# A change to a kernel

A Trainium2 kernel in Tile for eight cores. Each change is traced through the code before it is run; then its result is given, and at the end why.

## The inputs

From the reference program:

~~~python
D_MODEL = 1024
BATCH = 1
SEQ = 2048
DEPTH = 1
CHUNK = 64
Q_BLOCK = 128
EPS = 1e-6
SB_HEADS = 8
SB_HEAD_DIM = 64
SB_WIDTH = SB_HEADS * SB_HEAD_DIM
MLA_HEADS = 8
MLA_NOPE_DIM = 64
MLA_ROPE_DIM = 32
MLA_V_DIM = 64
MLA_Q_LORA = 384
MLA_KV_LORA = 256
MLA_QK_DIM = MLA_NOPE_DIM + MLA_ROPE_DIM
MLA_WIDTH = MLA_HEADS * MLA_V_DIM
ROPE_THETA = 10000.0
N_BRANCH = 2
IN_SPLIT_SIZES = (SB_WIDTH, SB_WIDTH, SB_WIDTH, SB_WIDTH,
                  MLA_Q_LORA, MLA_KV_LORA, MLA_ROPE_DIM, MLA_WIDTH,
                  N_BRANCH * D_MODEL)
IN_COLS = sum(IN_SPLIT_SIZES)
kernel_name = "hybrid_stickbreaking_mla_gated_block"
_drawn_inputs = setup_float32
def setup_float32(seed: int = 0) -> dict:
    key = jax.random.key(0)
    ks = jax.random.split(key, 16)
    f32 = jnp.float32
    def nrm(k, shape, fan_in):
        return jax.random.normal(k, shape, f32) * (fan_in ** -0.5)
    def gain(k, n):
        return 1.0 + 0.01 * jax.random.normal(k, (DEPTH, n), f32)
    return {
        "x": jax.random.normal(ks[0], (BATCH, SEQ, D_MODEL), f32),
        "norm_in_g": gain(ks[1], D_MODEL),
        "w_in": nrm(ks[2], (DEPTH, D_MODEL, IN_COLS), D_MODEL),
        "b_gate": 0.1 * jax.random.normal(ks[3], (DEPTH, N_BRANCH * D_MODEL), f32),
        "q_norm_g": gain(ks[4], MLA_Q_LORA),
        "w_q_up": nrm(ks[5], (DEPTH, MLA_Q_LORA, MLA_HEADS * MLA_QK_DIM), MLA_Q_LORA),
        "kv_norm_g": gain(ks[6], MLA_KV_LORA),
        "w_kv_up": nrm(ks[7], (DEPTH, MLA_KV_LORA, MLA_HEADS * (MLA_NOPE_DIM + MLA_V_DIM)), MLA_KV_LORA),
        "w_o_sb": nrm(ks[8], (DEPTH, SB_WIDTH, D_MODEL), SB_WIDTH),
        "w_o_mla": nrm(ks[9], (DEPTH, MLA_WIDTH, D_MODEL), MLA_WIDTH),
        "w_out": nrm(ks[10], (DEPTH, D_MODEL, D_MODEL), D_MODEL),
        "norm_f_g": 1.0 + 0.01 * jax.random.normal(ks[11], (D_MODEL,), f32),
    }
def setup_float32(seed=0):
    import zlib
    import numpy as np
    out = dict(_drawn_inputs(seed))
    spreads = {}
    factors = {'norm_in_g': 8.0, 'b_gate': 7.292, 'q_norm_g': 8.0, 'kv_norm_g': 8.0, 'norm_f_g': 5.653}
    for name, (base, spread) in spreads.items():
        noise = np.random.default_rng([zlib.crc32(name.encode()), seed]).standard_normal(out[name].shape)
        drawn = base * np.exp(spread * noise) if base else spread * noise
        out[name] = __import__('jax').numpy.asarray(drawn.astype(out[name].dtype))
    for name, factor in factors.items():
        out[name] = (out[name] * factor).astype(out[name].dtype)
    return out
def setup_inputs():
    return {k: jnp.asarray(v).astype(jnp.bfloat16) for k, v in setup_float32(0).items()}
~~~

## The kernel

This version passes the check below. Parts that the changes do not touch are left out, as marked.

~~~python
import numpy as np
import ml_dtypes
import concourse.bass as bass
from concourse import mybir
F32 = mybir.dt.float32
BF = mybir.dt.bfloat16
HF = mybir.dt.float16
ALU = mybir.AluOpType
AF = mybir.ActivationFunctionType
AX = mybir.AxisListType
GROUPS = [list(range(8))]
EPS = 1e-6
# ... lines 13 to 15 left out
def _rope_table():
    half = 16
# ... lines 18 to 23 left out
        for hh in range(4):
# ... lines 25 to 43 left out
    c[127, 1216:1344] = 1.0
    c[:, 768:896] = NEG
    c[64:128, 896:960] = NEG
    return c.astype(ml_dtypes.bfloat16)
def kernel(tc, ins, outs):
    nc = tc.nc
    out = outs[0]
    x = ins["x"]
# ... lines 52 to 60 stand in the diff
                    incs.append(cc.remote_dma_broadcast_einops(o, i, remote_sem=s, rearrange="R p S f -> S p R f"))
                else:
                    incs.append(cc.remote_dma_broadcast_einops(o, i, remote_sem=s, repeat="R p f -> S p R f"))
            for (o, i, kind), s, n in zip(pairs, cc.sems, incs):
                cc.wait_inc(s, n, acquire=[o])
    def after(ins_, dep):
        tc.add_manual_dep(ins_.ins, dep.ins.name, mybir.DependencyInfo(mybir.DependencyClass.Sync, mybir.DependencyReason.DATA), reason="queue order of the loads")
    ps = tc.psum_pool(name="ps", bufs=1)
    P = tc.sbuf_pool(name="pers", bufs=1)
    man = tc.manual_schedule(engines={ET.PE, ET.Activation, ET.DVE, ET.SP, ET.Pool})
    with ps as ps, P as P, man:
        def zt(name="z"):
            return ps.tile([128, 1024], F32, name=name, tag="z", bufs=3)
        def split(z, a):
            return z[:].rearrange("p (a b) -> p a b", a=a)
        cst = P.tile([128, 1344], BF, name="cst")
        ident = cst[:, 0:128]
        tri1 = cst[:, 256:384]
        tri2 = cst[:, 128:384]
        mask_m1 = cst[:, 384:448]
# ... lines 81 to 85 left out
        last = cst[:, 1216:1344]
        identh = P.tile([128, 128], HF, name="identh")
        zeros = P.tile([128, 1], F32, name="zeros")
        nhalf = P.tile([128, 1], F32, name="nhalf")
        x_sb = P.tile([128, 2, 1024], BF, name="x_sb")
        xT = P.tile([128, 8, 256], HF, name="xT")
        vecT = P.tile([128, 32], F32, name="vecT")
        gfb = P.tile([128, 1024], BF, name="gfb")
# ... lines 94 to 97 left out
        nM = P.tile([97, 2, 2048], HF, name="nM")
        vaug = P.tile([128, 16, 65], HF, name="vaug")
        gsig = P.tile([128, 16, 256], HF, name="gsig")
        silug = P.tile([128, 8, 256], HF, name="silug")
        wgr = P.tile([128, 8, 8, 2, 64], BF, name="wgr", tag="wgr", bufs=1)
# ... lines 103 to 110 left out
        L = {3: P.tile([128, 16, 512], HF, name="L3", tag="L3", bufs=1)}
        def qcols(tile, lo, hi, Q, c0):
            return tile[lo:hi, Q * 512 + c0:(Q + 1) * 512]
        def soft(Q, pr):
            c0 = 256 if pr == 2 * Q + 1 else 0
            diag = pr >= 2 * Q
            z = zt("zs")
            for i, (kk, qq, lo) in enumerate(((nKQ, nQK, 0), (nQK, nKQ, 64))):
                kt = 2 * pr + i
                nc.tensor.matmul(z[:, i * 512 + c0:(i + 1) * 512], kk[lo:lo + 64, kt * 128:(kt + 1) * 128], qcols(qq, lo, lo + 64, Q, c0), start=True, stop=not diag)
            if diag:
                nc.tensor.matmul(z[:, c0:c0 + 128], ident, tri1, start=False, stop=True)
                nc.tensor.matmul(z[:, 512 + c0:768 + c0], ident, tri2, start=False, stop=True)
            nc.scalar.activation(L[Q][:, 2 * pr:2 * pr + 2, c0:512], split(z, 2)[:, :, c0:512], AF.Softplus)
        soft_list = [(Q, pr) for Q in (3, 2, 1, 0) for pr in range(2 * Q + 1, -1, -1)]
        def softs(n):
            for _ in range(n):
# ... lines 128 to 144 stand in the diff
                carry[Q, kt] = None
            elif kt == nk - 2:
                carry[Q, kt] = (Lq[:, nk - 1, 256:512], 256)
            else:
                s = P.tile([128, 512], HF, name="s", tag="s", bufs=14)
                if kt == nk - 3:
                    nc.vector.memset(s[:, 0:256], 0.0)
                    nc.vector.tensor_tensor(s[:, 256:512], Lq[:, nk - 1, 256:512], Lq[:, nk - 2, 256:512], ALU.add)
                else:
                    nc.vector.tensor_tensor(s[:], carry[Q, kt + 1][0], Lq[:, kt + 1, :], ALU.add)
                carry[Q, kt] = (s[:], 0)
        order = [(Q, kt) for Q in (3, 2, 1, 0) for kt in range(4 * Q + 3, -1, -1)]
        done = [0]
        def soft_ready(Q, kt):
            return all((Q, pr) not in soft_list for pr in range((kt + 1) // 2, 2 * Q + 2))
        def more(n, lim):
            for _ in range(n):
# ... lines 162 to 173 stand in the diff
            wc = S.tile([128, 8, 672], BF, name="wc", tag="wc", bufs=1)
# ... lines 175 to 189 stand in the diff
            nc.sync.dma_start(out=wc[:], in_=win_v[:, :, 2048:2720])
            nc.sync.dma_start(out=wqu[:], in_=ins["w_q_up"][0].rearrange("(k p) c -> p k c", p=128))
            nc.sync.dma_start(out=wkvu[:], in_=ins["w_kv_up"][0].rearrange("(k p) c -> p k c", p=128))
            nc.sync.dma_start(out=wv[:], in_=win_v[:, :, 1024:1536])
# ... lines 194 to 204 stand in the diff
                nc.vector.tensor_scalar(st[:, 2 + t:3 + t], st[:, t:t + 1], 1.0 / 1024, EPS, ALU.mult, ALU.add)
                nc.scalar.activation(st[:, 2 + t:3 + t], st[:, 2 + t:3 + t], AF.Abs_reciprocal_sqrt)
                nc.vector.tensor_scalar(dg[:, t, :], identh[:], st[:, 2 + t:3 + t], None, ALU.mult)
                hp = zt("hp")
                hps.append(hp)
                for k in range(8):
                    nc.tensor.matmul(hp[:, k * 128:(k + 1) * 128], x_sb[:, t, k * 128:(k + 1) * 128], dg[:, t, :], start=True, stop=True)
            for t in range(2):
                ts_ = slice(t * 128, (t + 1) * 128)
# ... lines 214 to 224 stand in the diff
                for e in range(2):
                    nc.scalar.mul(dv[:, 0:2, e, :], zz[e * 64:e * 64 + 64, 0:2], scale)
                for e in range(2):
                    last = nc.vector.tensor_scalar_mul(dv[:, 2:4, e, :], zz[e * 64:e * 64 + 64, 2:4], scale)
                return last
            sQK = S.tile([128, 8, 256], HF, name="sQK")
            for i in range(2):
                z = zt()
                for e in range(4):
                    c0 = (i * 4 + e) * 128
                    for k in range(8):
                        nc.tensor.matmul(z[:, e * 256:(e + 1) * 256], wqk[:, k, c0:c0 + 128], xT[:, k, :], start=(k == 0), stop=(k == 7))
                qk_done = heads(z, sQK[i * 64:(i + 1) * 64], slice(0, 256), 0.125 if i == 0 else 1.0)
            rQK = S.tile([128, 8, 256], HF, name="rQK")
            rKQ = S.tile([128, 8, 256], HF, name="rKQ")
            a2a([(rQK[:], sQK[:], "a2a"), (rKQ[0:64], sQK[64:128], "a2a"), (rKQ[64:128], sQK[0:64], "a2a")])
            wg = S.tile([128, 8, 1024], BF, name="wg", tag="wqk", bufs=1)
            for i in range(2):
                d = nc.sync.dma_start(out=wg[:, :, i * 512:(i + 1) * 512], in_=win_v[:, :, (1536, 2720)[i]:(2048, 3232)[i]])
# ... lines 244 to 249 stand in the diff
            nc.vector.tensor_copy(wkr[:, :, 48:64], wc[:, :, 640:656])
            wqr = S.tile([128, 3, 2, 8, 32], BF, name="wqr")
            wqu_v = wqu[:].rearrange("p k (h e) -> p k h e", e=96)
            wqn = S.tile([128, 3, 8, 64], BF, name="wqn")
            wkn = S.tile([128, 2, 8, 64], BF, name="wkn")
            wkv_v = wkvu[:].rearrange("p k (h e) -> p k h e", e=128)
            for j in range(3):
# ... lines 257 to 266 left out
            for j in (0, 1, 2, 5, 3, 4):
                for k in range(8):
                    lw = wkr[:, k, :] if j == 5 else wc[:, k, j * 128:(j + 1) * 128]
                    nc.tensor.matmul(dsts[j], lw, xT[:, k, :], start=(k == 0), stop=(k == 7))
                if j == 2:
                    nc.scalar.activation(sq[:, 0:3, :], latA[:, 0:768].rearrange("p (a b) -> p a b", a=3), AF.Square)
            nc.scalar.activation(sq[:, 3:5, :], latB[:, 0:512].rearrange("p (a b) -> p a b", a=2), AF.Square)
            sM = S.tile([96, 8, 512], HF, name="sM", tag="sM", bufs=1)
            kt1 = S.tile([32, 256], F32, name="kt1")
            kt2 = S.tile([32, 256], F32, name="kt2")
            nc.vector.tensor_tensor(kt1[:], latA[0:32, 768:1024], rope[0:32, 0, :], ALU.mult)
            nc.vector.tensor_tensor(kt2[:], latA[32:64, 768:1024], rope[32:64, 1, :], ALU.mult)
# ... lines 279 to 290 stand in the diff
                    nc.tensor.matmul(zv[t][:], xT[:, k, t * 128:(t + 1) * 128], wv[:, k, :], start=(k == 0), stop=(k == 7))
                if t == 0:
                    for b, js in ((0, (0, 1, 2)), (1, (3, 4))):
                        for i, j in enumerate(js):
                            nc.tensor.matmul(latB[:, 512 + b * 256:768 + b * 256], ones[:], sq[:, j, :], start=(i == 0), stop=(i == len(js) - 1))
            cn = S.tile([128, 5, 256], HF, name="cn")
            inv = S.tile([128, 2, 256], F32, name="inv")
            nc.vector.tensor_scalar(inv[:, 0, :], latB[:, 512:768], 384.0 * EPS, None, ALU.add)
            nc.vector.tensor_scalar(inv[:, 1, :], latB[:, 768:1024], 256.0 * EPS, None, ALU.add)
            nc.scalar.activation(inv[:], inv[:], AF.Abs_reciprocal_sqrt)
            for j in range(5):
# ... lines 302 to 310 stand in the diff
                    for j in range(3):
                        o = (v * 2 + q4) * 256
                        nc.tensor.matmul(z[:, o:o + 256], wqr[:, j, v, q4 * 4:q4 * 4 + 4, :], cn[:, j, :], start=(j == 0), stop=(j == 2))
            r1 = S.tile([128, 2, 256], F32, name="r1")
            r2 = S.tile([128, 2, 256], F32, name="r2")
            zz = split(z, 4)
# ... lines 317 to 373 stand in the diff
            def gate_tanh(i):
                if i >= 4:
                    sl = silug[:, (i - 4) * 4:(i - 3) * 4, :]
                    th = S.tile([128, 4, 256], HF, name="th", tag="th", bufs=1)
                    nc.scalar.activation(th[:], sl, AF.Tanh, scale=0.5)
                    nc.vector.scalar_tensor_tensor(sl, th[:], 1.0, sl, ALU.add, ALU.mult)
                else:
                    sl = gsig[:, i * 4:i * 4 + 4, :]
                    nc.scalar.activation(sl, sl, AF.Tanh, scale=0.5)
# ... lines 383 to 392 left out
            def sb_z(Q, pr):
                c0 = 256 if pr == 2 * Q + 1 else 0
                z = zt("zb")
                for i in (1, 0):
                    kt = 2 * pr + i
                    b = i * 512
                    ca = carry[Q, kt]
                    nc.tensor.matmul(z[:, b + c0:b + 512], negU, L[Q][:, kt, c0:512], start=True, stop=ca is None)
                    if ca is not None:
                        nc.tensor.matmul(z[:, b + ca[1]:b + 512], negI, ca[0], start=False, stop=True)
                w = S.tile([128, 2, 512], HF, name="w", tag="w", bufs=3)
                nc.scalar.activation(w[:, :, c0:512], split(z, 2)[:, :, c0:512], AF.Exp)
                return w
            def sb_pv(Q, pr, w):
                if Q not in pvs:
                    pvs[Q] = ps.tile([128, 512], F32, name="pvs", tag="pvs", bufs=1)[:, 0:256].rearrange("p (a b) -> p a b", a=4)
                for i in (1, 0):
                    kt = 2 * pr + i
                    for j in range(max(0, kt - 4 * Q), 4):
                        nc.tensor.matmul(pvs[Q][:, j, :], w[:, i, j * 128:(j + 1) * 128], dV[:, kt, :], start=(kt == 4 * Q + 3 and j == 3), stop=False)
                        if kt == 0:
                            jt = 4 * Q + j
                            nc.tensor.matmul(pvs[Q][:, j, :], last, vN[:, jt, :], start=False, stop=(j == 3))
            def mla_z(Q, pr):
                c0 = 256 if pr == 2 * Q + 1 else 0
                diag = pr >= 2 * Q
                z = zt("zm")
                for i in range(2):
                    kt = 2 * pr + i
                    b = i * 512
                    t2 = kt // 8
                    nc.tensor.matmul(z[:, b + c0:b + 512], nM[:, 1, kt * 128:(kt + 1) * 128], nM[:, 0, Q * 512 + c0:(Q + 1) * 512], start=True, stop=not diag)
                    if diag:
                        o = b + c0
                        m = cst[:, 768:960] if i else mask_m2
                        nc.tensor.matmul(z[:, o:o + 64 + 128 * i], ident, m, start=False, stop=True)
                p = S.tile([128, 2, 512], BF, name="p", tag="p", bufs=3)
                nc.scalar.activation(p[:, :, c0:512], split(z, 2)[:, :, c0:512], AF.Exp)
                return p
            def mla_pv(Q, pr, p):
                if Q not in pvm:
                    pvm[Q] = ps.tile([128, 512], F32, name="pvm", tag="pvm", bufs=1)[:, 0:260].rearrange("p (a b) -> p a b", a=4)
                for i in range(2):
                    kt = 2 * pr + i
# ... lines 437 to 597 stand in the diff
~~~

## The check

Each version is built for the chip and then run in the instruction-level simulator with its race detector on. The run must end, and the outputs must be finite and agree with the reference within bounds. A version can fail by a data race, a semaphore race, a deadlock, NaN or inf, wrong values, a read of memory that it has not written, or a refusal by the build. The simulator fills memory that was never written with NaN and refuses most reads of bytes that still belong to an earlier tile. Tile gives a tile its slot at its first write; tiles of one tag take their slots in the order in which the code first writes them, while other ready work may be reordered; a deadlock over slots is found when the kernel is built.

## Change 1, to the kernel above

~~~diff
--- before.py
+++ after.py
@@ -52,9 +52,9 @@
     w_in = ins["w_in"]
     pid = nc.sync.partition_id()
     ET = mybir.EngineType
-    def a2a(pairs):
+    def a2a(pairs, stream=None):
         outs_ = [o for o, _, _ in pairs]
-        with tc.collective(replica_groups=GROUPS, shared_outs=outs_, sems=len(pairs)) as cc:
+        with tc.collective(replica_groups=GROUPS, shared_outs=outs_, sems=len(pairs), stream=stream) as cc:
             incs = []
             for (o, i, kind), s in zip(pairs, cc.sems):
                 if kind == "a2a":
@@ -128,17 +128,16 @@
                 soft(*soft_list.pop(0))
         carry = {}
         def gate(i):
-            z = zt("zg")
-            for e in range(4):
+            def unit(e):
+                z = zt("zg")
                 for k in range(8):
                     lw = wgr[:, k, (i - 4) * 4 + e, :, :] if i >= 4 else wgl[i // 2][:, k, ((i % 2) * 4 + e) * 128:((i % 2) * 4 + e + 1) * 128]
-                    nc.tensor.matmul(z[:, e * 256:(e + 1) * 256], lw, xT[:, k, :], start=(k == 0), stop=(k == 7))
-                yield
-            if i >= 4:
-                nc.vector.tensor_copy(silug[:, (i - 4) * 4:(i - 3) * 4, :], split(z, 4))
-            else:
-                nc.vector.tensor_tensor(gsig[:, i * 4:i * 4 + 4, :], split(z, 4), vecT[:, 8 + i * 4:12 + i * 4].unsqueeze(2).to_broadcast([128, 4, 256]), ALU.add)
-            yield
+                    nc.tensor.matmul(z[:, 0:256], lw, xT[:, k, :], start=(k == 0), stop=(k == 7))
+                if i >= 4:
+                    nc.vector.tensor_copy(silug[:, (i - 4) * 4 + e, :], z[:, 0:256])
+                else:
+                    nc.vector.tensor_scalar(gsig[:, i * 4 + e, :], z[:, 0:256], vecT[:, 8 + i * 4 + e:9 + i * 4 + e], None, ALU.add)
+            return [lambda e=e: unit(e) for e in range(4)]
         def sums(Q, kt):
             Lq, nk = L[Q], 4 * Q + 4
             if kt == nk - 1:
@@ -162,12 +161,13 @@
                 if done[0] < min(lim, len(order)) and soft_ready(*order[done[0]]):
                     sums(*order[done[0]])
                     done[0] += 1
-        def step(g, n=1):
-            for _ in range(n):
-                next(g, None)
-        def drain(g):
-            for _ in g:
-                pass
+        def mix(u, v):
+            keyed = [((i + 0.5) / len(l), j, f) for j, l in enumerate((u, v)) for i, f in enumerate(l)]
+            return [f for _, _, f in sorted(keyed, key=lambda t: t[:2])]
+        def pace(units, slots):
+            for _ in range(-(-len(units) // slots)):
+                if units:
+                    units.pop(0)()
         with tc.sbuf_pool(name="ph1", bufs=1) as S:
             wqk = S.tile([128, 8, 1024], BF, name="wqk", tag="wqk", bufs=1)
             wv = S.tile([128, 8, 512], BF, name="wv", tag="wv", bufs=1)
@@ -175,15 +175,14 @@
             wqu = S.tile([128, 3, 768], BF, name="wqu")
             wkvu = S.tile([128, 2, 1024], BF, name="wkvu")
             rope = S.tile([128, 2, 256], F32, name="rope")
-            vec = S.tile([32, 128], BF, name="vec")
+            vec = S.tile([8, 128], BF, name="vec")
+            vec2 = S.tile([32, 128], BF, name="vec2")
             st = S.tile([128, 8], F32, name="st")
-            for Q in range(4):
-                nc.sync.dma_start(out=x_sb[(Q % 2) * 64:(Q % 2) * 64 + 64, Q // 2, :], in_=x[0, bass.ds(Q * 512 + pid * 64, 64), :])
+            xv = x[0].rearrange("(t h s) d -> h s t d", t=2, h=2)
+            for h in range(2):
+                nc.sync.dma_start(out=x_sb[h * 64:h * 64 + 64], in_=xv[h, bass.ds(pid * 64, 64)])
             nc.scalar.dma_start(out=cst[:], in_=cd[:, :])
             nc.scalar.dma_start(out=vec[0:8, :], in_=ins["norm_in_g"][0].rearrange("(a b) -> a b", b=128))
-            nc.scalar.dma_start(out=vec[8:24, :], in_=ins["b_gate"][0].rearrange("(a b) -> a b", b=128))
-            nc.scalar.dma_start(out=vec[24:27, :], in_=ins["q_norm_g"][0].rearrange("(a b) -> a b", b=128))
-            nc.scalar.dma_start(out=vec[27:29, :], in_=ins["kv_norm_g"][0].rearrange("(a b) -> a b", b=128))
             nc.scalar.activation(st[:, 7:8], nhalf[:], AF.Abs_reciprocal_sqrt)
             for i in range(2):
                 nc.sync.dma_start(out=wqk[:, :, i * 512:(i + 1) * 512], in_=win_v[:, :, i * 512:(i + 1) * 512])
@@ -194,11 +193,12 @@
             nc.sync.dma_start(out=rope[:], in_=rd[bass.ds(pid, 1), :, :, :].rearrange("o p a b -> (o p) a b"))
             sqj = S.tile([128, 2, 1024], BF, name="sqj", tag="sM", bufs=1)
             nc.scalar.activation(sqj[:, 0], x_sb[:, 0, :], AF.Square, accum_out=st[:, 0:1])
+            nc.scalar.dma_start(out=vec2[0:16, :], in_=ins["b_gate"][0].rearrange("(a b) -> a b", b=128))
+            nc.vector.tensor_copy(identh[:], ident)
             nc.vector.scalar_tensor_tensor(sqj[:, 1], x_sb[:, 1, :], 1.0, x_sb[:, 1, :], ALU.mult, ALU.mult, accum_out=st[:, 1:2])
-            nc.vector.tensor_copy(identh[:], ident)
             vp = ps.tile([128, 2048], BF, name="vp", tag="z", bufs=3)
-            nc.tensor.transpose(vp[:, 0:29], vec[0:29, :], cst[0:29, 0:29])
-            nc.vector.tensor_copy(vecT[:, 0:29], vp[:, 0:29])
+            nc.tensor.transpose(vp[:, 0:8], vec[0:8, :], cst[0:8, 0:8])
+            nc.vector.tensor_copy(vecT[:, 0:8], vp[:, 0:8])
             dg = S.tile([128, 2, 128], HF, name="dg")
             hps = []
             for t in range(2):
@@ -214,11 +214,8 @@
                 nc.vector.tensor_tensor(xT[:, 0:4, ts_], split(hps[t], 8)[:, 0:4], vecT[:, 0:4].unsqueeze(2).to_broadcast([128, 4, 128]), ALU.mult)
                 for k in range(4, 8):
                     nc.scalar.activation(xT[:, k, ts_], hps[t][:, k * 128:(k + 1) * 128], AF.Copy, scale=vecT[:, k:k + 1])
-            gsc = S.tile([128, 5], F32, name="gsc")
-            nc.vector.tensor_scalar_mul(gsc[:, 0:3], vecT[:, 24:27], float(np.sqrt(384.0 / 96.0)))
-            nc.vector.tensor_scalar_mul(gsc[:, 3:5], vecT[:, 27:29], 16.0)
-            ones = S.tile([128, 128], BF, name="ones")
-            nc.vector.memset(ones[:], 1.0)
+            nc.scalar.dma_start(out=vec2[16:19, :], in_=ins["q_norm_g"][0].rearrange("(a b) -> a b", b=128))
+            nc.scalar.dma_start(out=vec2[19:21, :], in_=ins["kv_norm_g"][0].rearrange("(a b) -> a b", b=128))
             def heads(z, dst, cols, scale=1.0):
                 zz = split(z, 4)
                 dv = dst[:, :, cols].rearrange("p (a e) f -> p a e f", e=2)
@@ -244,6 +241,14 @@
                 after(d, qk_done)
             d = nc.sync.dma_start(out=wgl[0][:], in_=win_v[:, :, 3232:4256])
             after(d, qk_done)
+            vp = ps.tile([128, 2048], BF, name="vp2", tag="z", bufs=3)
+            nc.tensor.transpose(vp[:, 0:21], vec2[0:21, :], cst[0:21, 0:21])
+            nc.vector.tensor_copy(vecT[:, 8:29], vp[:, 0:21])
+            gsc = S.tile([128, 5], F32, name="gsc")
+            nc.vector.tensor_scalar_mul(gsc[:, 0:3], vecT[:, 24:27], float(np.sqrt(384.0 / 96.0)))
+            nc.vector.tensor_scalar_mul(gsc[:, 3:5], vecT[:, 27:29], 16.0)
+            ones = S.tile([128, 128], BF, name="ones")
+            nc.vector.memset(ones[:], 1.0)
             wkr = S.tile([128, 8, 64], BF, name="wkr")
             nc.vector.tensor_copy(wkr[:, :, 0:32], wc[:, :, 640:672])
             nc.vector.tensor_copy(wkr[:, :, 32:48], wc[:, :, 656:672])
@@ -279,12 +284,14 @@
             nc.vector.tensor_tensor(kt1[:], kt1[:], kt2[:], ALU.add)
             nc.vector.tensor_copy(nQK[:].rearrange("p (q r f) -> p q r f", q=4, r=8), rQK[:].rearrange("p r (q f) -> p q r f", q=4))
             nc.vector.tensor_copy(nKQ[:].rearrange("p (q r f) -> p q r f", q=4, r=8), rKQ[:].rearrange("p r (q f) -> p q r f", q=4))
-            sVV = S.tile([128, 8, 2, 2, 2, 64], HF, name="sVV")
+            sV = [S.tile([128, 8, 2, 2, 64], HF, name=f"sV{b}") for b in range(2)]
             def vrows(z, b, t):
-                nc.scalar.copy(sVV[:, :, b, t, 0, :], z.rearrange("p (a b) -> p a b", a=8))
+                nc.scalar.copy(sV[b][:, :, t, 0, :], z.rearrange("p (a b) -> p a b", a=8))
             def vdup(b):
-                nc.gpsimd.tensor_copy(sVV[0:64, :, b, :, 1, :], sVV[64:128, :, b, :, 0, :])
-                return nc.gpsimd.tensor_copy(sVV[64:128, :, b, :, 1, :], sVV[0:64, :, b, :, 0, :])
+                nc.gpsimd.tensor_copy(sV[b][0:64, :, :, 1, :], sV[b][64:128, :, :, 0, :])
+                nc.gpsimd.tensor_copy(sV[b][64:128, :, :, 1, :], sV[b][0:64, :, :, 0, :])
+            def send(b):
+                return (rVV[:, b], sV[b][:].rearrange("p s t v f -> p s (t v f)"), "a2a")
             zv = [ps.tile([128, 512], F32, name=f"zv{t}", tag=("pvs", "pvm")[t], bufs=1) for t in range(2)]
             for t in range(2):
                 for k in range(8):
@@ -302,9 +309,15 @@
                 nc.vector.scalar_tensor_tensor(cn[:, j, :], dsts[j], gsc[:, j:j + 1], inv[:, 0 if j < 3 else 1, :], ALU.mult, ALU.mult)
             for t in range(2):
                 vrows(zv[t][:], 0, t)
+            nc.gpsimd.tensor_copy(sM[64:96, :, 256:512], kt1[:].unsqueeze(1).to_broadcast([32, 8, 256]))
             vdup(0)
-            softs(2)
-            nc.gpsimd.tensor_copy(sM[64:96, :, 256:512], kt1[:].unsqueeze(1).to_broadcast([32, 8, 256]))
+            z = zt()
+            for t in range(2):
+                for j in range(2):
+                    nc.tensor.matmul(z[:, t * 512:(t + 1) * 512], cn[:, 3 + j, t * 128:(t + 1) * 128], wkv_v[:, j, :, 64:128], start=(j == 0), stop=(j == 1))
+            for t in range(2):
+                vrows(z[:, t * 512:(t + 1) * 512], 1, t)
+            softs(1)
             z = zt()
             for v in range(2):
                 for q4 in range(2):
@@ -317,57 +330,51 @@
             nc.vector.tensor_tensor(r1[:], zz[:, 0:2], rope[:, 0, :].unsqueeze(1).to_broadcast([128, 2, 256]), ALU.mult)
             nc.vector.tensor_tensor(r2[:], zz[:, 2:4], rope[:, 1, :].unsqueeze(1).to_broadcast([128, 2, 256]), ALU.mult)
             for i in range(4):
-                (nc.vector if i < 3 else nc.gpsimd).tensor_tensor(sM[64:96, :, 0:256].rearrange("p (q i) f -> p i q f", i=4)[:, i], r1[i * 32:(i + 1) * 32], r2[i * 32:(i + 1) * 32], ALU.add)
+                nc.vector.tensor_tensor(sM[64:96, :, 0:256].rearrange("p (q i) f -> p i q f", i=4)[:, i], r1[i * 32:(i + 1) * 32], r2[i * 32:(i + 1) * 32], ALU.add)
+            vdup(1)
             softs(1)
             z = zt()
             for e in range(4):
                 for j in range(3):
                     nc.tensor.matmul(z[:, e * 256:(e + 1) * 256], wqn[:, j, e * 2:e * 2 + 2, :], cn[:, j, :], start=(j == 0), stop=(j == 2))
             heads(z, sM[0:64], slice(0, 256))
-            softs(1)
             z = zt()
             for e in range(4):
                 for j in range(2):
                     nc.tensor.matmul(z[:, e * 256:(e + 1) * 256], wkn[:, j, e * 2:e * 2 + 2, :], cn[:, 3 + j, :], start=(j == 0), stop=(j == 1))
             heads(z, sM[0:64], slice(256, 512))
-            softs(1)
-            z = zt()
-            for t in range(2):
-                for j in range(2):
-                    nc.tensor.matmul(z[:, t * 512:(t + 1) * 512], cn[:, 3 + j, t * 128:(t + 1) * 128], wkv_v[:, j, :, 64:128], start=(j == 0), stop=(j == 1))
-            for t in range(2):
-                vrows(z[:, t * 512:(t + 1) * 512], 1, t)
-            vdup(1)
             rM = S.tile([96, 8, 512], HF, name="rM", tag="wc", bufs=1)
-            rVV = S.tile([128, 8, 512], HF, name="rVV", tag="wv", bufs=1)
-            a2a([(rM[:], sM[:], "a2a"), (rVV[:], sVV[:].rearrange("p s b t v f -> p s (b t v f)"), "a2a")])
+            rVV = S.tile([128, 2, 8, 256], HF, name="rVV", tag="wv", bufs=1)
+            a2a([send(0), send(1), (rM[:], sM[:], "a2a")])
             for k in range(8):
                 nc.gpsimd.tensor_copy(wgr[:, k].rearrange("p h b d -> p b h d"), wg[:, k, :].rearrange("p (b h d) -> p b h d", b=2, h=8))
-            def assemble():
-                for b in (1, 0):
-                    rv = rVV[:].rearrange("p r (b t v f) -> p b t v r f", b=2, t=2, v=2)
+            def assemble_qk():
+                for i in range(2):
+                    got = nc.vector.tensor_copy(nM[0:96, i, :].rearrange("p (q r f) -> p q r f", q=4, r=8), rM[:, :, i * 256:(i + 1) * 256].rearrange("p r (q f) -> p q r f", q=4))
+                return got
+            def assemble_v():
+                for b in range(2):
+                    rv = rVV[:, b].rearrange("p r (t v f) -> p t v r f", t=2, v=2)
                     for hi in range(2):
                         for par in range(2):
                             o = (vaug[:, :, 0:64] if b else vN[:]).rearrange("p (t q j) f -> p t q j f", t=2, q=2)
                             for t in range(2):
-                                got = nc.vector.tensor_copy(o[hi * 64:hi * 64 + 64, t, par], rv[hi * 64:hi * 64 + 64, b, t, par ^ hi, hi::2, :])
-                for i in range(2):
-                    nc.vector.tensor_copy(nM[0:96, i, :].rearrange("p (q r f) -> p q r f", q=4, r=8), rM[:, :, i * 256:(i + 1) * 256].rearrange("p r (q f) -> p q r f", q=4))
-                return got
-            g0 = gate(0)
-            for _ in range(2):
+                                nc.vector.tensor_copy(o[hi * 64:hi * 64 + 64, t, par], rv[hi * 64:hi * 64 + 64, t, par ^ hi, hi::2, :])
+            units = gate(0)
+            while len(soft_list) > 12:
                 softs(1)
-                step(g0, 2)
-                more(8, 16)
-            drain(g0)
-            softs(1)
+                pace(units, len(soft_list) - 11)
+                more(4, 16)
             more(16, 16)
-            got = assemble()
+            got = assemble_qk()
+            assemble_v()
         with tc.sbuf_pool(name="ph2", bufs=1, reuse_waits="tile") as S:
             for Q in range(3):
                 L[Q] = S.tile([128, 4 * Q + 4, 512], HF, name=f"L{Q}", tag=f"L{Q}", bufs=1)
             wgl.append(S.tile([128, 8, 1024], BF, name="wgl1", tag="wgl1", bufs=1))
             wo = S.tile([128, 2, 4, 1024], BF, name="wo")
+            gfb2 = S.tile([128, 512], BF, name="gfb2")
+            x4 = S.tile([128, 2, 512], BF, name="x4")
             pvs, pvm = {}, {}
             osend = [S.tile([128, 8, 64], BF, name=f"os{t}") for t in range(4)]
             orecv = [S.tile([128, 8, 64], BF, name=f"or{t}") for t in range(4)]
@@ -437,161 +444,186 @@
                     for j in range(max(0, kt - 4 * Q), 4):
                         nc.tensor.matmul(pvm[Q][:, j, :], p[:, i, j * 128:(j + 1) * 128], vaug[:, kt, :], start=(kt == 0 and j == 0), stop=(kt == 4 * Q + 3))
             def mla_max(Q):
-                t, R0 = Q // 2, (Q % 2) * 4
                 mc = S.tile([128, 4, 2], F32, name="mc", tag="mc", bufs=2)
+                mb = S.tile([128, 4], HF, name="mb", tag="mb", bufs=2)
                 nc2 = Q // 2 + 1
-                for j in range(4):
-                    nk = 4 * Q + j + 1
-                    for c in range(nc2):
-                        n = min(8, nk - c * 8)
-                        last = c == nc2 - 1
-                        z = zt("zx")
-                        for hh in range((n + 3) // 4):
-                            m = min(4, n - hh * 4)
-                            fin = last and hh == (n + 3) // 4 - 1
-                            nc.tensor.matmul(z[:, hh * 512:hh * 512 + m * 128], nM[0:96, 0, (4 * Q + j) * 128:(4 * Q + j + 1) * 128], nM[0:96, 1, (c * 8 + hh * 4) * 128:(c * 8 + hh * 4 + m) * 128], start=True, stop=not fin)
-                            if fin:
-                                nc.tensor.matmul(z[:, n * 128 - 64:n * 128], ident, mask_m1, start=False, stop=True)
-                        nc.vector.tensor_reduce(mc[:, j, c:c + 1], z[:, 0:n * 128], AX.X, ALU.max)
-                        yield
-                mb = S.tile([128, 4], HF, name="mb", tag="mb", bufs=2)
-                nc.vector.tensor_reduce(mb[:], mc[:, :, 0:nc2], AX.X, ALU.max)
-                yield
-                mt = zt("mt")
-                for j in range(4):
-                    nc.tensor.matmul(mt[0:1, j * 128:(j + 1) * 128], mb[:, j:j + 1], ident, start=True, stop=True)
-                nc.vector.tensor_scalar_mul(nM[96:97, 0, Q * 512:(Q + 1) * 512], mt[0:1, 0:512], -1.0)
-                yield
+                def unit(j, c):
+                    n = min(8, 4 * Q + j + 1 - c * 8)
+                    last = c == nc2 - 1
+                    z = zt("zx")
+                    for hh in range((n + 3) // 4):
+                        m = min(4, n - hh * 4)
+                        fin = last and hh == (n + 3) // 4 - 1
+                        nc.tensor.matmul(z[:, hh * 512:hh * 512 + m * 128], nM[0:96, 0, (4 * Q + j) * 128:(4 * Q + j + 1) * 128], nM[0:96, 1, (c * 8 + hh * 4) * 128:(c * 8 + hh * 4 + m) * 128], start=True, stop=not fin)
+                        if fin:
+                            nc.tensor.matmul(z[:, n * 128 - 64:n * 128], ident, mask_m1, start=False, stop=True)
+                    nc.vector.tensor_reduce(mc[:, j, c:c + 1], z[:, 0:n * 128], AX.X, ALU.max)
+                def most():
+                    nc.vector.tensor_reduce(mb[:], mc[:, :, 0:nc2], AX.X, ALU.max)
+                def turn():
+                    mt = zt("mt")
+                    for j in range(4):
+                        nc.tensor.matmul(mt[0:1, j * 128:(j + 1) * 128], mb[:, j:j + 1], ident, start=True, stop=True)
+                    nc.vector.tensor_scalar_mul(nM[96:97, 0, Q * 512:(Q + 1) * 512], mt[0:1, 0:512], -1.0)
+                us = [lambda j=j, c=c: unit(j, c) for j in range(4) for c in range(nc2)]
+                if Q == 0:
+                    us = [lambda i=i: (unit(2 * i, 0), unit(2 * i + 1, 0)) for i in range(2)]
+                return us + [most, turn]
             def finish_quad(Q):
-                t, R0 = Q // 2, (Q % 2) * 4
                 ob = S.tile([128, 4, 128], BF, name="ob", tag="ob", bufs=2)
                 rec = S.tile([128, 4, 1], F32, name="rec", tag="rec", bufs=2)
                 nc.vector.reciprocal(rec[:], pvm[Q][:, :, 64:65])
                 nc.vector.tensor_scalar_mul(ob[:, :, 0:64], pvs[Q], 0.5)
                 nc.vector.tensor_tensor(ob[:, :, 64:128], pvm[Q][:, :, 0:64], rec[:].to_broadcast([128, 4, 64]), ALU.mult)
-                yield
-                tr = ps.tile([128, 2048], BF, name="tr", tag="z", bufs=3)
-                for j in range(4):
-                    nc.tensor.transpose(tr[:, j * 128:(j + 1) * 128], ob[:, j, :], ident)
-                nc.vector.tensor_copy(osend[Q][:], tr[:, 0:512].rearrange("p (a b) -> p a b", a=8))
-                a2a([(orecv[Q][:], osend[Q][:], "a2a")])
-                yield
-            def final(Qs):
-                n = 64 * len(Qs)
-                a, t = Qs[0] * 64, Qs[0] // 2
-                lo = a % 128
-                cols, prt = slice(a, a + n), slice(lo, lo + n)
-                og = S.tile([128, 2, 4, 128], BF, name="og", tag="og", bufs=2)
-                for Q in Qs:
-                    o = (Q - Qs[0]) * 64
-                    qs = slice(Q * 64, Q * 64 + 64)
-                    for br in range(2):
-                        b = slice(br * 64, br * 64 + 64)
-                        for par in range(2):
-                            nc.vector.tensor_tensor(og[par * 64:par * 64 + 64, br, :, o:o + 64], orecv[Q][b, par::2, :], silug[b, par::2, qs], ALU.mult)
-                mT = S.tile([128, 8, 128], BF, name="mT", tag="mT", bufs=2)
-                yield "A"
-                for half in range(2):
-                    y = zt("y")
-                    for br in range(2):
-                        for c4 in range(4):
-                            ct = half * 4 + c4
-                            for hp in range(4):
-                                nc.tensor.matmul(y[:, br * 512 + c4 * n:br * 512 + (c4 + 1) * n], wo[:, br, hp, ct * 128:(ct + 1) * 128], og[:, br, hp, 0:n], start=(hp == 0), stop=(hp == 3))
-                        yield
-                    t1 = S.tile([128, 4, 128], BF, name="t1", tag="t1", bufs=2)
-                    t2 = S.tile([128, 4, 128], BF, name="t2", tag="t2", bufs=2)
-                    for br, tt in ((0, t1), (1, t2)):
-                        nc.vector.scalar_tensor_tensor(tt[:, :, 0:n], gsig[:, br * 8 + half * 4:br * 8 + half * 4 + 4, cols], 1.0, y[:, br * 512:br * 512 + 4 * n].rearrange("p (a b) -> p a b", a=4), ALU.add, ALU.mult)
-                    nc.vector.tensor_tensor(mT[:, half * 4:half * 4 + 4, 0:n], t1[:, :, 0:n], t2[:, :, 0:n], ALU.add)
-                yield "B"
-                r = S.tile([128, 1024], F32, name="r", tag={2: "L2", 1: "L1", 0: "L0"}[Qs[0]], bufs=1)
-                st = S.tile([128, 4], F32, name="st2", tag="st2", bufs=2)
-                j2 = S.tile([128, 1024], BF, name="j2", tag="j2", bufs=1)
-                z = zt("zo")
-                for half in range(2):
+                def turn():
+                    tr = ps.tile([128, 2048], BF, name="tr", tag="z", bufs=3)
+                    for j in range(4):
+                        nc.tensor.transpose(tr[:, j * 128:(j + 1) * 128], ob[:, j, :], ident)
+                    nc.vector.tensor_copy(osend[Q][:], tr[:, 0:512].rearrange("p (a b) -> p a b", a=8))
+                    a2a([(orecv[Q][:], osend[Q][:], "a2a")])
+                return turn
+            class Final:
+                def __init__(self, Qs):
+                    self.Qs, self.n = Qs, 64 * len(Qs)
+                    self.cols = slice(Qs[0] * 64, Qs[0] * 64 + self.n)
+                    self.og = S.tile([128, 2, 4, 128], BF, name="og", tag="og", bufs=2)
+                    self.mT = S.tile([128, 8, 128], BF, name="mT", tag="mT", bufs=2)
+                    self.st = S.tile([128, 4], F32, name="st2", tag="st2", bufs=3)
+                    self.t1 = {}
+                def gated(self):
+                    for Q in self.Qs:
+                        o = (Q - self.Qs[0]) * 64
+                        qs = slice(Q * 64, Q * 64 + 64)
+                        for br in range(2):
+                            b = slice(br * 64, br * 64 + 64)
+                            for par in range(2):
+                                nc.vector.tensor_tensor(self.og[par * 64:par * 64 + 64, br, :, o:o + 64], orecv[Q][b, par::2, :], silug[b, par::2, qs], ALU.mult)
+                def y(self, br, part):
+                    n = self.n
+                    w = 512 // n
+                    c0 = part * w
+                    z = zt("y")
+                    for c in range(w):
+                        for hp in range(4):
+                            nc.tensor.matmul(z[:, c * n:(c + 1) * n], wo[:, br, hp, (c0 + c) * 128:(c0 + c + 1) * 128], self.og[:, br, hp, 0:n], start=(hp == 0), stop=(hp == 3))
+                    tt = S.tile([128, w, n], BF, name="tt", tag="tt", bufs=4)
+                    nc.vector.scalar_tensor_tensor(tt[:], gsig[:, br * 8 + c0:br * 8 + c0 + w, self.cols], 1.0, z[:, 0:512].rearrange("p (a b) -> p a b", a=w), ALU.add, ALU.mult)
+                    if br == 0:
+                        self.t1[part] = tt
+                    else:
+                        nc.vector.tensor_tensor(self.mT[:, c0:c0 + w, 0:n], self.t1[part][:], tt[:], ALU.add)
+                def ys(self):
+                    return [lambda br=br, p=p: self.y(br, p) for p in range(self.n // 64) for br in range(2)]
+                def project(self, half):
+                    hs = slice(half * 512, (half + 1) * 512)
+                    if half == 0:
+                        self.r = S.tile([128, 1024], F32, name="r", tag="L2", bufs=1)
+                    z = zt("zo")
                     for ct in range(8):
-                        nc.tensor.matmul(z[prt, half * 512:(half + 1) * 512], mT[:, ct, 0:n], wout[:, ct, half * 512:(half + 1) * 512], start=(ct == 0), stop=(ct == 7))
-                    hs = slice(half * 512, (half + 1) * 512)
-                    nc.vector.scalar_tensor_tensor(r[prt, hs], z[prt, hs], 0.5, x_sb[prt, t, hs], ALU.mult, ALU.add)
-                    nc.scalar.activation(j2[prt, hs], r[prt, hs], AF.Square, accum_out=st[prt, half:half + 1])
-                    if half == 0:
-                        nc.vector.tensor_scalar(st[prt, 2:3], st[prt, 0:1], 1.0 / 1024, EPS, ALU.mult, ALU.add)
-                        yield
-                yield "C"
-                nc.scalar.activation(st[prt, 3:4], st[prt, 1:2], AF.Abs_reciprocal_sqrt, scale=1.0 / 1024, bias=st[prt, 2:3])
-                of = S.tile([128, 2, 512], BF, name="of", tag="of", bufs=2)
-                evp, evt = {2: (P, "L3"), 1: (P, "wgr"), 0: (S, "wgl1")}[Qs[0]]
-                ev = evp.tile([128, 2, 8, 512], BF, name="ev", tag=evt, bufs=1)
-                for half in range(2):
-                    hs = slice(half * 512, (half + 1) * 512)
-                    nc.vector.scalar_tensor_tensor(of[prt, half], r[prt, hs], st[prt, 3:4], gfb[prt, hs], ALU.mult, ALU.mult)
-                a2a([(ev[prt, half], of[prt, half], "ag") for half in range(2)])
-                for half in range(2):
-                    for Q in Qs:
-                        p0 = (Q % 2) * 64
+                        nc.tensor.matmul(z[:, 0:512], self.mT[:, ct, :], wout[:, ct, hs], start=(ct == 0), stop=(ct == 7))
+                    nc.vector.scalar_tensor_tensor(self.r[:, hs], z[:, 0:512], 0.5, x_sb[:, self.Qs[0] // 2, hs], ALU.mult, ALU.add)
+                    j2 = S.tile([128, 512], BF, name="j2", tag="j2", bufs=1)
+                    nc.scalar.activation(j2[:], self.r[:, hs], AF.Square, accum_out=self.st[:, half:half + 1])
+                def norm(self):
+                    st = self.st
+                    nc.vector.tensor_scalar(st[:, 2:3], st[:, 0:1], 1.0 / 1024, EPS, ALU.mult, ALU.add)
+                    nc.vector.scalar_tensor_tensor(st[:, 3:4], st[:, 1:2], 1.0 / 1024, st[:, 2:3], ALU.mult, ALU.add)
+                    nc.gpsimd.tensor_tensor(st[:, 2:3], st[:, 3:4], nhalf[:], ALU.pow)
+                    of = S.tile([128, 2, 512], BF, name="of", tag="of", bufs=1)
+                    ev = P.tile([128, 2, 8, 512], BF, name="ev", tag="L3", bufs=1)
+                    for half in range(2):
+                        hs = slice(half * 512, (half + 1) * 512)
+                        nc.vector.scalar_tensor_tensor(of[:, half], self.r[:, hs], st[:, 2:3], gfb[:, hs], ALU.mult, ALU.mult)
+                    a2a([(ev[:, half], of[:, half], "ag") for half in range(2)], stream="out")
+                    for half in range(2):
+                        for Q in self.Qs:
+                            p0 = (Q % 2) * 64
+                            ov = out[0, Q * 512:(Q + 1) * 512, half * 512:(half + 1) * 512].rearrange("(r p) d -> p r d", p=64)
+                            nc.sync.dma_start(out=ov, in_=ev[p0:p0 + 64, half])
+                def project64(self):
+                    Q = self.Qs[0]
+                    z = zt("zo")
+                    for ct in range(8):
+                        for half in range(2):
+                            nc.tensor.matmul(z[half * 64:half * 64 + 64, 0:512], self.mT[:, ct, 0:64], wout[:, ct, half * 512:(half + 1) * 512], start=(ct == 0), stop=(ct == 7))
+                    self.r = S.tile([128, 512], F32, name="r64", tag=f"L{Q}", bufs=1)
+                    j2 = S.tile([128, 512], BF, name="j2", tag="j2", bufs=1)
+                    nc.vector.scalar_tensor_tensor(self.r[:], z[:, 0:512], 0.5, x4[:, Q, :], ALU.mult, ALU.add)
+                    nc.scalar.activation(j2[:], self.r[:], AF.Square, accum_out=self.st[:, 0:1])
+                def norm64(self):
+                    Q, st = self.Qs[0], self.st
+                    for a, b in ((0, 64), (64, 0)):
+                        nc.vector.tensor_scalar(st[a:a + 64, 1:2], st[b:b + 64, 0:1], 1.0 / 1024, EPS, ALU.mult, ALU.add)
+                    nc.vector.scalar_tensor_tensor(st[:, 3:4], st[:, 0:1], 1.0 / 1024, st[:, 1:2], ALU.mult, ALU.add)
+                    nc.gpsimd.tensor_tensor(st[:, 2:3], st[:, 3:4], nhalf[:], ALU.pow)
+                    of = S.tile([128, 512], BF, name="of64", tag="of", bufs=1)
+                    nc.vector.scalar_tensor_tensor(of[:], self.r[:], st[:, 2:3], gfb2[:], ALU.mult, ALU.mult)
+                    evp, evt = {1: (P, "wgr"), 0: (S, "wgl1")}[Q]
+                    ev = evp.tile([128, 8, 512], BF, name="ev64", tag=evt, bufs=1)
+                    a2a([(ev[:], of[:], "ag")], stream="out")
+                    for half in range(2):
                         ov = out[0, Q * 512:(Q + 1) * 512, half * 512:(half + 1) * 512].rearrange("(r p) d -> p r d", p=64)
-                        nc.sync.dma_start(out=ov, in_=ev[p0:p0 + 64, half])
-                yield
-            def chain(*gs):
-                for g in gs:
-                    yield from g
+                        nc.sync.dma_start(out=ov, in_=ev[half * 64:half * 64 + 64])
             d = nc.sync.dma_start(out=wgl[1][:], in_=win_v[:, :, 4256:5280])
             after(d, got)
             for i in range(2):
                 d = nc.sync.dma_start(out=wo[:, i], in_=ins[("w_o_sb", "w_o_mla")[i]][0].rearrange("(h p) c -> p h c", p=128))
                 after(d, got)
             nc.sync.dma_start(out=gfb[:], in_=ins["norm_f_g"].rearrange("(o d) -> o d", o=1).to_broadcast([128, 1024]))
-            fill = chain(mla_max(3), gate(1))
+            for half in range(2):
+                hp_ = slice(half * 64, half * 64 + 64)
+                nc.sync.dma_start(out=gfb2[hp_], in_=ins["norm_f_g"][half * 512:(half + 1) * 512].rearrange("(o d) -> o d", o=1).to_broadcast([64, 512]))
+                for Q in range(2):
+                    nc.sync.dma_start(out=x4[hp_, Q, :], in_=x_sb[Q * 64:Q * 64 + 64, 0, half * 512:(half + 1) * 512])
+            units = mix(mla_max(3), gate(1))
             while soft_list:
                 softs(1)
-                step(fill, 2 if len(soft_list) % 2 else 1)
+                pace(units, len(soft_list) + 1)
                 if len(soft_list) == 5:
                     diffv()
-            drain(fill)
             wout = P.tile([128, 8, 1024], BF, name="wout", tag="wgl0", bufs=1)
             nc.sync.dma_start(out=wout[:], in_=ins["w_out"][0].rearrange("(k p) c -> p k c", p=128))
-            f = {Q: final(q) for Q, q in ((2, (2, 3)), (1, (1,)), (0, (0,)))}
-            def upto(g, mark):
-                for v in g:
-                    if v == mark:
-                        return
-            fills = {3: (gate(4), mla_max(2), gate(5)), 2: (mla_max(1), gate(2)), 1: (mla_max(0), gate(3)), 0: ()}
-            tanhs = {3: (), 2: (0, 1, 4, 5), 1: (2, 3), 0: ()}
-            pend = None
+            f2, f1 = Final((2, 3)), Final((1,))
+            def tanh(*gs):
+                return [lambda g=g: gate_tanh(g) for g in gs]
+            work = {
+                3: lambda: mix(gate(4) + tanh(0) + gate(5) + tanh(4, 1) + gate(2) + tanh(5), mla_max(2)),
+                2: lambda: mix(gate(3) + tanh(2), mla_max(1)) + tanh(3),
+                1: lambda: mla_max(0) + [f2.gated] + f2.ys() + [lambda: f2.project(0), lambda: f2.project(1), f2.norm],
+                0: lambda: [lambda: None, lambda: None, f1.gated],
+            }
+            prev, turn = None, None
             for Q in (3, 2, 1, 0):
-                fill = chain(*([pend] if pend else []), *fills[Q])
                 n = 2 * Q + 2
-                pp = None
+                units = work[Q]()
+                slots = 2 * n
                 for i in range(n):
-                    pr = n - 1 - i
-                    w = sb_z(Q, pr)
-                    if pp is not None:
-                        mla_pv(Q, i - 1, pp)
-                    step(fill)
-                    pp = mla_z(Q, i)
-                    if Q == 2 and i < 4:
-                        gate_tanh(tanhs[Q][i])
-                    sb_pv(Q, pr, w)
+                    w = sb_z(Q, n - 1 - i)
+                    if prev:
+                        sb_pv(prev[0], prev[2], prev[3])
+                    pace(units, slots)
+                    slots -= 1
+                    p = mla_z(Q, i)
+                    if prev:
+                        mla_pv(prev[0], prev[1], prev[4])
+                        if prev[0] != Q:
+                            units.insert(min(1, len(units)), finish_quad(prev[0]))
                     more(2, 40)
-                    step(fill, 1 if Q > 1 else 3)
-                    if Q == 0 and i == 0:
-                        upto(f[2], "A")
-                mla_pv(Q, n - 1, pp)
-                drain(fill)
-                if Q == 1:
-                    gate_tanh(2)
-                    gate_tanh(3)
-                pend = finish_quad(Q)
-                step(pend)
-            next(f[2])
-            step(pend)
-            upto(f[2], "B")
-            upto(f[2], "C")
-            upto(f[1], "A")
-            step(f[2])
-            upto(f[1], "B")
-            upto(f[1], "C")
-            upto(f[0], "A")
-            step(f[1])
-            drain(f[0])
+                    pace(units, slots)
+                    slots -= 1
+                    prev = (Q, i, n - 1 - i, w, p)
+            sb_pv(0, 0, prev[3])
+            mla_pv(0, 1, prev[4])
+            turn = finish_quad(0)
+            ys = f1.ys()
+            ys[0]()
+            turn()
+            f0 = Final((0,))
+            ys[1]()
+            f1.project64()
+            f0.gated()
+            f1.norm64()
+            for u in f0.ys():
+                u()
+            f0.project64()
+            f0.norm64()
~~~

### Trace

1. Hunks in order.
 - `a2a` gains `stream=None`, handed to `tc.collective`.
 - `gate(i)` becomes four closures, each with its own `zt("zg")`, columns 0:256.
 - `step`/`drain` become `mix`/`pace`.
 - `vec` splits into `vec` [8,128] and `vec2` [32,128]; `x_sb` arrives in two DMAs instead of four.
 - The 29-row transpose splits into 8 rows and 21 rows (`vp2`, tag z); `gsc` and `ones` move later.
 - `sVV` becomes `sV[0..1]`; `rVV` becomes [128,2,8,256]; one collective has three pairs.
 - The value projection moves ahead of the rope queries; `softs` calls are redistributed.
 - ph2 adds `gfb2` and `x4`; `mla_max` and `finish_quad` return closures and `Final` is a class; the tail has `project64`/`norm64`; the main loop lags its PV matmuls by one trip.

2. Input load. `"(t h s) d -> h s t d"` gives row t*1024+h*512+s. Slice `xv[h, ds(pid*64,64)]` is [64,2,1024], put at partitions h*64. Before, Q went to partition (Q%2)*64, slot Q//2; Q=2t+h, so the bytes match.

3. Does anything read `vecT` columns 8:29 before the later transpose? `xT` scaling uses 0:8 only, written by the first copy. `gsc` (24:29) now follows `nc.vector.tensor_copy(vecT[:, 8:29], vp[:, 0:21])`. `vec2` rows: 0:16 b_gate, 16:19 q_norm, 19:21 kv_norm, so columns 8:24, 24:27, 27:29 as the readers expect. The odd count of 21 zeroes only a half-word past the last element by the Trainium skill's PSUM page; the copy stops at 21. `ones` is set before the `latB` sum matmuls.

4. Gate units. `z[:, 0:256]` is 1024 bytes, in one bank. The pointer scalar is column 8+i*4+e, matching the former broadcast 8+i*4..12+i*4. `wgl[i // 2]` is evaluated when called: gates 0 and 1 use `wgl[0]`, gates 2 and 3 run after `wgl.append`.

5. Soft counts. The list holds 8+6+4+2=20. Two `softs(1)` leave 18; `while len(soft_list) > 12` runs six trips and ends at 12, exactly after the eight Q=3 entries. L[0..2] do not exist yet, so 12 is the right stop. `pace(units, len-11)` on four units: slots 6,5,4,3 pop one each, all gone. In ph2 there are 14 units (10 of `mla_max(3)`, 4 of gate 1): slots 12 and 11 pop two each, leaving 10 for 10 slots, one each. Gate 1 is therefore finished before `wout` takes tag `wgl0`.

6. Value exchange. `sV[b]` [128,8,2,2,64] flattens to [128,8,256], as does `rVV[:, b]`. `rVV` is 8192 bytes, equal to `wv`'s 8*512*2. In `vdup`, the first copy reads rows 64:128 slot 0 and writes rows 0:64 slot 1; neither copy reads what the other writes. `assemble_v` indexes `t, par ^ hi, hi::2`, the old indices with b taken earlier. `assemble_v` still precedes `diffv` and every PV read in program order.

7. Rope add i=3 moved to VectorE: r1 and r2 both start at partition 96, the same quadrant, so the Trainium skill's two-input quadrant hazard does not arise.

8. Tag `s`, 14 slots: can a new sum need a slot with a later reader? At Q=3 trip i, `sb_z` reads s numbers 2i-2 and 2i-1, then `more(2,40)` creates 12+2i and 13+2i, needing precisely those slots. At trip 1: reads 0,1, makes 14,15. Trip 5 makes 22,23 after reading 8,9. Trip 7 makes 24,25, needing 10,11, read at trip 6. Q=2 trip 0 makes 26,27 (needs 12,13, read at Q=3 trip 7); trip 1 makes 28,29 after reading 14,15; trip 3 makes 30,31, needing 16,17, read at trip 2. No reader lies later.

9. Lagged loop. `prev = (Q, i, n-1-i, w, p)` is fed as `sb_pv(Q, pr, w)` and `mla_pv(Q, i, p)`: indices agree. Two w and two p are live against 3 slots. Tags `pvs`/`pvm` have one slot: at Q's trip 0 the old quad's last PV runs and `finish_quad(prev[0])` emits its three reads immediately as an argument; `pvs[Q]` is first written at trip 1. Closed. PSUM is 3*2+1+1=8 banks.

10. Is `orecv[2]` filled before `f2.gated`? Q=1 has 12 units and 8 slots: trip 0 pops both max units, then the turn goes in at index 1 of 10. Slot 7 with 11 units pops `most` and that turn; slot 6 pops the max turn and `gated`. The collective precedes the read. For Q=0, [noop,noop,gated]: slot 4 pops a noop, the turn is inserted, slot 3 pops noop, slot 2 the turn, slot 1 `gated`. `orecv[1]` is in place.

11. Tanh order: gates 4, 5, 2 precede tanh 4, 5, 2 in a list whose keys rise, and `mix` keeps that order. tanh(3) follows the whole mix with gate 3. The last slot of each Q pops everything, so nM row 96 for the next Q is written in time. silug and gsig are ready for `f2`.

12. Reused tags in `Final`. `r` on L2 is first written during Q=1, after the last `sb_z(2,·)`; `ev` on L3 (16384 bytes both) likewise after Q=3; `ev64` on wgr after gate 5, and on wgl1 after gate 3; r64 on L1/L0 after the loop. og and mT have 2 slots: f0's need f2's, last read in Q=1. tt has two live of 4.

13. `project64`: two accumulation chains interleave in one bank, at partitions 0:64 and 64:128. Does the second start clear the first's bits? The Trainium skill's PSUM page gives the zero region as bank times written quadrants, and these are disjoint quadrants; it also lets different column tiles share a bank. Closed.

14. `norm64`: rows of the two halves sit 64 apart; st[a,1] takes st[b,0]/1024+EPS, then st[:,0]/1024 is added. EPS enters once. `x4[hp_, Q]` and `gfb2[hp_]` carry column half by partition half, and the output DMA maps partition half back. `norm` does the same sum along columns.

15. The pow: `nc.gpsimd.tensor_tensor(st[:, 2:3], st[:, 3:4], nhalf[:], ALU.pow)`. All operands are SBUF fp32 [128,1]. The fill of `nhalf` is in left-out lines; its name fits -0.5. The Trainium skill does not say whether Pool takes pow. `stream="out"` also rests on an unseen builder. Both stay as residual doubt, not findings.

16. ph2 space: +1024 (`gfb2`) +2048 (`x4`) -1024 (`j2`) -2048 (`of`); tt equals t1+t2. Growth is about 32 bytes.

17. Nothing traced fails. The riskiest access is the single-slot `pvs`/`pvm` reuse under the lag, closed by `finish_quad(prev[0])` being evaluated inside `units.insert` before the next trip's `sb_pv`. The forecast is a pass, with a builder refusal of pow or a stream problem as the leading alternatives.

Verdict before the run: it passes the check (chance of passing: 79 in 100).

### Result

The version passed the check.

## Why change 1 passed

A near version read memory that it had not written, or went out of bounds:

~~~text
concourse.bass_interp.WorkerFailure: Worker process crashed during simulation: 1 (exit code 1), 2 (exit code 1), 3 (exit code 1), 4 (exit code 1), 5 (exit code 1), 6 (exit code 1), 7 (exit code 1), 8 (exit code 1)
Worker 1 raised RuntimeError: Attempt to read data for sbuf tensor or1_633 (id: 84) accessed memory that's potentially conflicting with
- rKQ_272 (line 236, id: 38)
(The other workers' errors are in this exception's `raised`, and on stderr.)
~~~

From that version to this one:

~~~diff
--- before.py
+++ after.py
@@ -591,5 +591,5 @@
                 2: lambda: mix(gate(3) + tanh(2), mla_max(1)) + tanh(3),
                 1: lambda: mla_max(0) + [f2.gated] + f2.ys() + [lambda: f2.project(0), lambda: f2.project(1), f2.norm],
-                0: lambda: [f1.gated],
+                0: lambda: [lambda: None, lambda: None, f1.gated],
             }
             prev, turn = None, None
~~~

One place easy to break is the order of units in the Q=0 round. `f1.gated` reads `orecv[1]`, whose only writer is the `a2a` in the closure that `finish_quad(1)` returns. That closure enters the list only after the first `pace(units, slots)` of trip 0.

With `[lambda: None, lambda: None, f1.gated]` and `slots = 4`, the first call pops one no-op. `units.insert(min(1, len(units)), ...)` then gives no-op, turn, gated. Slots 3, 2 and 1 pop them in that order, so the exchange is written first.

The near version has `0: lambda: [f1.gated]`. One unit over four slots still pops one, because `pace` rounds up. So `f1.gated` reads `orecv[1]` before `finish_quad(1)` is even called. The message names `or1_633`, the tile `or1`, and says the read touches memory potentially conflicting with `rKQ_272`, an earlier tile. By the code's order, `or1` had no write yet; by the stated Tile rule, a tile gets its slot at its first write.

One no-op would not do (not run): after it pops, the turn goes in at index 1, behind `f1.gated`. The deciding rule comes from the code (`pace` and `insert`); the message confirms the read.

The trace in hindsight. The forecast was right. Step 10 decided it: it ran the Q=0 slots by hand, no-op, no-op, turn, gated, and recounts correctly, as does its Q=1 count of 12 units over 8 slots. It did not ask what happens without the no-ops, and step 17 ranked the `pvs`/`pvm` reuse as riskier.

One false count: step 8's "creates 12+2i and 13+2i" holds only for trips 1 to 5. Trips 0 and 6 create none, and trip 7 creates 24 and 25, as the same step later says; its conclusion stands. Step 11 places tanh 2 in one list with gate 2. The code has gate 2 in the Q=3 list and `tanh(2)` in the Q=2 list, which runs later, so the order it needs holds.

The pass settles step 15's doubts for the build and simulator: `ALU.pow` on Pool, `stream="out"`, and the value of `nhalf`, which rested on left-out lines. It says nothing of the chip.

To carry over. When instructions are dealt out from a list whose count is rounded up and a producer is inserted into that list midway, run the pops by hand and check that the producer is popped before its reader, however short the list.
